# A change to a kernel

A Trainium2 kernel in raw Bass. Each change is traced through the code before it is run; then its result is given, and at the end why.

## The inputs

From the reference program:

~~~python
D_MODEL = 2048
BATCH = 1
SEQ = 256
DEPTH = 2
N_A = DEPTH // 2
N_B = DEPTH - N_A
POOL_WINDOWS = (2, 4, 8, 16)
N_POOL_GROUPS = len(POOL_WINDOWS)
POOL_GROUP = D_MODEL // N_POOL_GROUPS
N_HEADS = 16
QK_NOPE_DIM = 128
QK_ROPE_DIM = 64
QK_DIM = QK_NOPE_DIM + QK_ROPE_DIM
V_DIM = 128
Q_LORA_RANK = 512
KV_LORA_RANK = 512
ROPE_BASE = 10000.0
ATTN_SCALE = 1.0 / math.sqrt(QK_DIM)
Q_BLOCK = 128
FFN_MULT = 256
D_FF = ((8 * D_MODEL + 3 * FFN_MULT - 1) // (3 * FFN_MULT)) * FFN_MULT
NORM_EPS = 1e-6
POS_OFFSET_MAX = 4096
kernel_name = "yoco_pool_mla_hybrid"
_drawn_inputs = setup_inputs
def setup_inputs(seed: int = 0) -> dict:
    key = jax.random.key(seed)
    ks = jax.random.split(key, 24)
    f32 = jnp.float32
    def dense(k, shape, fan_in):
        return jax.random.normal(k, shape, f32) * (fan_in ** -0.5)
    def gain(k, shape):
        return 1.0 + 0.05 * jax.random.normal(k, shape, f32)
    x = jax.random.normal(ks[0], (BATCH, SEQ, D_MODEL), f32)
    positions = (jax.random.randint(ks[1], (BATCH, 1), 0, POS_OFFSET_MAX, dtype=jnp.int32)
                 + jnp.arange(SEQ, dtype=jnp.int32)[None, :])
    return {
        "x": x,
        "positions": positions,
        "pool_norm": gain(ks[2], (N_A, D_MODEL)),
        "pool_w": dense(ks[3], (N_A, N_POOL_GROUPS, POOL_GROUP, POOL_GROUP), POOL_GROUP),
        "pool_scale": gain(ks[4], (N_A, D_MODEL)),
        "kv_in_norm": gain(ks[5], (D_MODEL,)),
        "w_kv_a": dense(ks[6], (D_MODEL, KV_LORA_RANK + QK_ROPE_DIM), D_MODEL),
        "kv_latent_norm": gain(ks[7], (KV_LORA_RANK,)),
        "w_kv_b": dense(ks[8], (KV_LORA_RANK, N_HEADS * (QK_NOPE_DIM + V_DIM)), KV_LORA_RANK),
        "attn_norm": gain(ks[9], (N_B, D_MODEL)),
        "w_q_a": dense(ks[10], (N_B, D_MODEL, Q_LORA_RANK), D_MODEL),
        "q_latent_norm": gain(ks[11], (N_B, Q_LORA_RANK)),
        "w_q_b": dense(ks[12], (N_B, Q_LORA_RANK, N_HEADS * QK_DIM), Q_LORA_RANK),
        "w_o": dense(ks[13], (N_B, N_HEADS * V_DIM, D_MODEL), N_HEADS * V_DIM),
        "ffn_norm": gain(ks[14], (DEPTH, D_MODEL)),
        "w_gate": dense(ks[15], (DEPTH, D_MODEL, D_FF), D_MODEL),
        "w_up": dense(ks[16], (DEPTH, D_MODEL, D_FF), D_MODEL),
        "w_down": dense(ks[17], (DEPTH, D_FF, D_MODEL), D_FF),
        "final_norm": gain(ks[18], (D_MODEL,)),
    }
def setup_inputs(seed=0):
    import zlib
    import numpy as np
    out = dict(_drawn_inputs(seed))
    spreads = {}
    factors = {'kv_in_norm': 5.579, 'kv_latent_norm': 5.946, 'attn_norm': 8.0, 'q_latent_norm': 8.0}
    for name, (base, spread) in spreads.items():
        noise = np.random.default_rng([zlib.crc32(name.encode()), seed]).standard_normal(out[name].shape)
        drawn = base * np.exp(spread * noise) if base else spread * noise
        out[name] = __import__('jax').numpy.asarray(drawn.astype(out[name].dtype))
    for name, factor in factors.items():
        out[name] = (out[name] * factor).astype(out[name].dtype)
    return out
~~~

## The kernel

This version passes the check below. Parts that the changes do not touch are left out, as marked.

~~~python
from contextlib import ExitStack
import numpy as np
import concourse.bass as bass
from concourse import mybir
F32 = mybir.dt.float32
F32R = mybir.dt.float32r
I32 = mybir.dt.int32
ALU = mybir.AluOpType
ACT = mybir.ActivationFunctionType
P = 128
SEQ = 256
D_MODEL = 2048
D_FF = 5632
WINDOWS = (2, 4, 8, 16)
HEADS = 16
NOPE, ROPE, V_DIM = 128, 64, 128
LATENT = 512
ATTN_SCALE = 1.0 / float(np.sqrt(NOPE + ROPE))
EPS = 1e-6
DT = D_MODEL // P
LT = LATENT // P
GROUPS = len(WINDOWS)
GT = DT // GROUPS
PAD = max(WINDOWS)
HG = HEADS // 2
WARM_UP = 8
X_CUTS = (0, 1, 2, 4, 8, 12, 16)
# ... lines 28 to 34 stand in the diff
FH = PASS_TILES[-1]
RING_SLOTS = 8
PLAIN_SLOTS = 3
SPLIT_SLOTS = 4
TILES = 8
KTS = DT // 4
WIDE = 2 * P
COLS = 4 * P
LAST = D_MODEL // COLS
LAST_DT = DT - COLS // P
KPC = 2
LAST_CHUNKS = FH // KPC
Y_CUTS = (0, D_MODEL // 8, D_MODEL * 3 // 8, D_MODEL * 5 // 8, D_MODEL * 13 // 16, D_MODEL)
V_PIECES, A_PIECES = (0, 1, 2), (3, 4)
BODY = RING_SLOTS
C_IDENT = 0
C_MASK = C_IDENT + P
C_FREQ = C_MASK + 2 * P
C_SIGN = C_FREQ + 1
C_COLS = C_SIGN + 1
SPILL = P + PAD
BAND_IN = SPILL + P
B_FIRST, B_SECOND, B_LOW, B_COLS = 0, SEQ, SEQ + P, SEQ + P + PAD
G_POOL, G_SCALE, G_KV, G_ATTN, G_FFN0, G_FFN1, G_FINAL, G_LKV, G_LQ, G_COLS = (
    0, DT, 2 * DT, 3 * DT, 4 * DT, 5 * DT, 6 * DT, 7 * DT, 7 * DT + LT, 7 * DT + 2 * LT)
PRODUCTS = ("P1", "P5", "P6", "P2", "P7", "P3", "P4")
QUARTERS = ("W11", "W12", "W22", "W21")
READS = {"P1": "W11", "P5": "W11", "P6": "W11", "P2": "W21", "P7": "W12", "P3": "W22", "P4": "W21"}
def up_order(q):
    groups = PASS_GROUPS[q]
    seven = [("S", g, r, c) for g in range(groups) for r in PRODUCTS for c in range(2)]
    plain = [("P", p, c) for p in range(PASS_TILES[q] - 2 * groups) for c in range(4)]
    lead, tail = PASS_LEAD[q], PASS_TAIL
    order, mixed, done = plain[:lead], plain[lead:len(plain) - tail], 0
    for k, s in enumerate(seven):
        order.append(s)
        upto = (k + 1) * len(mixed) // len(seven)
        order += mixed[done:upto]
        done = upto
    return order + plain[len(plain) - tail:]
UP_ORDER = [up_order(q) for q in range(PASSES)]
PLAIN_TILES = [t - 2 * g for t, g in zip(PASS_TILES, PASS_GROUPS)]
PLAIN_BEFORE = [sum(PLAIN_TILES[:q]) for q in range(PASSES + 1)]
GROUPS_BEFORE = [sum(PASS_GROUPS[:q]) for q in range(PASSES + 1)]
UPS = [f"up{q}" for q in range(PASSES)]
DOWNS = [f"down{q}" for q in range(PASSES)]
def chunk_plan():
    chunks, tiles, c, t = {}, {}, 0, 0
    ffn = [((f"up{q}", len(UP_ORDER[q]), 2 * PLAIN_TILES[q]), (f"down{q}", 2 * DT, DT)) for q in range(PASSES)]
    first, second = sum(ffn[:LAYER_PASSES], ()), sum(ffn[LAYER_PASSES:], ())
    for name, nc_, nt in (
        ("pool", 2 * GROUPS, DT),
        *first,
        ("qa", 2 * LT, LT), ("kva", 2 * LT, LT), ("kpe", 2, 2),
        ("heads", 4 * HG, 8 * HG), ("wo", 2 * DT, DT),
        *second[:-1], (DOWNS[-1], 2 * LAST_DT, LAST_DT), ("last", LAST_CHUNKS, 2),
    ):
        chunks[name], tiles[name] = c, t
        c, t = c + nc_, t + nt
    chunks["end"] = c
    return chunks, tiles
CHUNK, TILE = chunk_plan()
def up_pass(n):
    for q in range(PASSES):
        if CHUNK[UPS[q]] <= n < CHUNK[DOWNS[q]]:
            return q
    return None
def up_step(n):
    q = up_pass(n)
    return None if q is None else UP_ORDER[q][n - CHUNK[UPS[q]]]
PLAIN_AT = [CHUNK[UPS[q]] + k for q in range(PASSES) for k, s in enumerate(UP_ORDER[q]) if s[0] == "P"]
PLAIN_NO = {n: k for k, n in enumerate(PLAIN_AT)}
GROUP_AT = {(GROUPS_BEFORE[q] + s[1], s[2], s[3]): CHUNK[UPS[q]] + k
            for q in range(PASSES) for k, s in enumerate(UP_ORDER[q]) if s[0] == "S"}
def raw_slot(n):
    s = up_step(n)
    if s is None:
        return n % RING_SLOTS
    if s[0] == "P":
        return RING_SLOTS + PLAIN_NO[n] % PLAIN_SLOTS
# ... lines 115 to 117 left out
def freed_by(g, w, c):
    return GROUP_AT[g, {"W11": "P2", "W12": "P7", "W22": "P3", "W21": "P4"}[w], c]
def wanted_by(g, w, c):
    return GROUP_AT[g, {"W11": "P1", "W12": "P1", "W22": "P5", "W21": "P2"}[w], c]
# ... lines 122 to 139 left out
def load_numbers():
    numbers, count, order = {}, [0] * (RING_SLOTS + PLAIN_SLOTS), []
    for n in range(CHUNK["end"]):
# ... lines 143 to 145 left out
        elif n == CHUNK[UPS[q]]:
# ... lines 147 to 167 left out
def trunk(nc, xT, positions, consts, bands, gains, pool_first, pool_w, w_kv_a, w_k_pe, w_q_a, w_kv_k, w_kv_v, w_q_nope, w_q_pe,
          w_o, w_plain, w_group, w_down_first, w_down_rest, w_last, final_gain, out):
    with ExitStack() as ctx:
# ... lines 171 to 245 left out
        ps = ctx.enter_context(nc.psum_tensor("ps", [P, 8, 512], F32))
# ... lines 247 to 266 left out
        part_copied = sem("part_copied")
        part_summed = sem("part_summed")
        part_gated = sem("part_gated")
        part_product = sem("part_product")
        part_turned = sem("part_turned")
# ... lines 272 to 274 left out
        lo_ready = sem("lo_ready")
# ... lines 276 to 362 left out
        def _(sp):
            def load(n, src, i=None):
# ... lines 365 to 374 left out
                elif before >= 0:
# ... lines 376 to 468 left out
        def _(pe):
# ... lines 470 to 513 left out
                if by_rows:
                    for s in range(2):
                        mm = pe.matmul(ps[:, STATS, SEQ + 2 * s:SEQ + 2 * s + 2], square_sum[:, s * P:(s + 1) * P],
                                       ones[:, 0:2], start=False, stop=(s == 1))
                mm.then_inc(stats_summed, 1)
            pe.wait_ge(ones_ready, 1)
            for _ in range(WARM_UP):
                pe.matmul(ps[:, SCORES, 0:P], ones[:, :], ones[:, :], start=True, stop=True)
            def pool_product(g, half):
                c = 2 * g + half
                for j in range(2):
                    kt = 2 * half + j
                    pe.wait_ge(w_part[c] if c < 2 and j == 0 else landed[c], 16)
                    pe.wait_ge(pool_gained, GT * g + kt + 1)
                    for s in range(2):
                        if kt == 0 and g == 3:
                            pe.wait_ge(z_ready, 2 * (g - 2) + s + 1)
                        mm = pe.matmul(ps[:, product_bank(g, s), :], x_pool[:, GT * g + kt, s * P:(s + 1) * P],
                                       raw[:, c, j * GT * P:(j + 1) * GT * P], start=(kt == 0), stop=(kt == GT - 1))
                mm.then_inc(chunks_used, 1)
            def token_squares():
                pe.wait_ge(quarter_ready, 4)
                for s in range(2):
                    mm = pe.matmul(ps[:, s, 0:2], x_square[:, DT - GT, s * P:(s + 1) * P], ones[:, 0:2],
                                   start=True, stop=True)
                mm.then_inc(stats_summed, 1)
            def mix(g):
                pe.wait_ge(z_ready, 2 * g + 2)
                for j in range(GT):
                    t = GT * g + j
                    if t >= 4 and t not in (12, 13):
                        pe.wait_ge(evacuated, t - 3)
                    bank = mix_bank(t)
                    first_hi, first_lo = (z[:, g % 2, 0, part, j * P:(j + 1) * P] for part in range(2))
                    second_hi, second_lo = (z[:, g % 2, 1, part, j * P:(j + 1) * P] for part in range(2))
                    pe.matmul(ps[:, bank, 0:SEQ], first_hi, band[:, g, B_FIRST:B_FIRST + SEQ], start=True, stop=False)
                    pe.matmul(ps[:, bank, 0:SPILL], first_lo, band[:, g, B_FIRST:B_FIRST + SPILL], start=False,
                              stop=False)
                    pe.matmul(ps[:, bank, 0:PAD], first_hi, band[:, g, B_LOW:B_LOW + PAD], start=False, stop=False)
                    pe.matmul(ps[:, bank, P:SEQ], second_hi, band[:, g, B_SECOND:B_SECOND + P], start=False,
                              stop=False)
                    pe.matmul(ps[:, bank, P:SEQ], second_lo, band[:, g, B_SECOND:B_SECOND + P], start=False,
                              stop=True).then_inc(mixed, 1)
            pool_product(0, 0)
            pool_product(0, 1)
            pool_product(1, 0)
            pool_product(1, 1)
            pool_product(2, 0)
            token_squares()
            pool_product(2, 1)
            pe.wait_ge(band_ready, 3)
            mix(0)
            pool_product(3, 0)
            pe.wait_ge(band_ready, 6)
            mix(1)
            pool_product(3, 1)
            mix(2)
            def plain_chunk(q, k):
                _, p, c = UP_ORDER[q][k]
                n, t, half = CHUNK[UPS[q]] + k, TILE[UPS[q]] + 2 * p + c // 2, c % 2
                pe.wait_ge(lo_ready, made(n))
                if half == 0:
                    bank_free(t)
                for j in range(TILES):
                    kt = half * TILES + j
                    mm = product3(n, j, t % 4, xg[:, kt, :], kt == 0, kt == DT - 1)
                mm.then_inc(chunks_used, 1)
            def group_chunk(q, k):
                _, number, r, c = UP_ORDER[q][k]
                n, g = CHUNK[UPS[q]] + k, GROUPS_BEFORE[q] + number
                s = n % SPLIT_SLOTS
                pe.wait_ge(lo_ready, made(n))
                if c == 0:
                    if r == "P1" and g >= 2:
                        pe.wait_ge(part_product, 4 * (g - 1))
                    elif r == "P5":
                        pe.wait_ge(mix_ready, 4 * (q // LAYER_PASSES + 1))
                        if g >= 1:
                            pe.wait_ge(part_summed, 3 * g)
                    elif r == "P6":
                        pe.wait_ge(part_copied, 3 * g + 1)
                    elif r == "P7":
                        pe.wait_ge(part_copied, 3 * g + 3)
                    elif r == "P3":
                        pe.wait_ge(part_copied, 3 * g + 2)
                    elif r == "P4":
                        pe.wait_ge(part_summed, 3 * g + 2)
                if r in ("P5", "P3"):
                    dst = ps[:, PAIR, 0:WIDE]
                elif r == "P2":
                    dst = ps[:, PAIR, WIDE:]
                else:
                    dst = ps[:, chain_bank(g), 0:WIDE]
                for j in range(KTS):
                    kt = c * KTS + j
                    if r in MIXES:
                        x_hi, x_lo = (mix_hi_lo[:, MIXES.index(r), kt, part, :] for part in range(2))
                    else:
                        first = P if r == "P4" else 0
                        of = kt if r == "P1" else TILES + kt
                        x_hi, x_lo = (xg[:, of, part * SEQ + first:part * SEQ + first + P] for part in range(2))
                    wh, wl = (w[:, s, j * WIDE:(j + 1) * WIDE] for w in (w_hi, w_lo))
                    pe.matmul(dst, x_hi, wh, start=(kt == 0 and r in ("P1", "P5")), stop=False,
                              skip_group_check=True)
                    pe.matmul(dst, x_hi, wl, start=False, stop=False, skip_group_check=True)
                    mm = pe.matmul(dst, x_lo, wh, start=False, stop=(kt == TILES - 1),
                                   skip_group_check=True)
                mm.then_inc(chunks_used, 1)
            def turn_parts(g):
                pe.wait_ge(part_product, 4 * g + 4)
                if g >= 1:
                    pe.wait_ge(group_ready, g)
                else:
                    pe.wait_ge(const_landed, 16)
                for k, at in enumerate((0, 3, 1, 2)):
                    mm = pe.transpose(ps[:, STATS, k * P:(k + 1) * P], part[:, at, P:], const[:, C_IDENT:C_IDENT + P])
                mm.then_inc(part_turned, 1)
            def act_wait(q, kt):
                groups = PASS_GROUPS[q]
                if kt >= 2 * groups:
                    pe.wait_ge(act_ready, PLAIN_BEFORE[q] + kt - 2 * groups + 1)
                elif kt % 2 == 0:
                    pe.wait_ge(group_ready, GROUPS_BEFORE[q] + kt // 2 + 1)
            def ffn(q, xg_before=None, stats=None):
                n0, t0 = CHUNK[UPS[q]], TILE[UPS[q]]
                begin = 0
                if q % LAYER_PASSES == 0:
                    begin = 4
                    if q == 0:
                        first_tiles(n0, t0, xg_before, (0,))
                        mix(GROUPS - 1)
                        first_tiles(n0, t0, xg_before, (1, 2, 3))
                    else:
                        first_tiles(n0, t0, xg_before)
                for k in range(begin, len(UP_ORDER[q])):
                    if stats is not None and k == 5:
                        sum_over_partitions(stats, by_rows=True)
                    g = ended(q, k - 4, "P4")
                    if g is not None:
                        turn_parts(g)
                    if UP_ORDER[q][k][0] == "P":
                        plain_chunk(q, k)
                    else:
                        group_chunk(q, k)
                n0, t0, kts = CHUNK[DOWNS[q]], TILE[DOWNS[q]], PASS_TILES[q] // 2
                if q == PASSES - 1:
                    return
                long_tile(n0, t0, act, kts, each=lambda kt: act_wait(q, kt))
                for d in range(1, 4):
                    long_tile(n0 + 2 * d, t0 + d, act, kts)
                with pe.Fori(0, DT // 4 - 1) as i:
                    for d in range(4):
                        long_tile(n0 + BODY + 2 * d, t0 + 4 + d, act, kts, i, 4)
            ffn(0, 0, 1)
            ffn(1)
            ffn(2)
            for m in range(LT):
                long_tile(CHUNK["qa"] + 2 * m, TILE["qa"] + m, xg, TILES,
                          each=(lambda kt: pe.wait_ge(xg_ready, DT + kt + 1)) if m == 0 else None)
                if m == 0:
                    sum_over_partitions(2)
            for m in range(LT):
                long_tile(CHUNK["kva"] + 2 * m, TILE["kva"] + m, xk, TILES,
                          each=(lambda kt: pe.wait_ge(xg_ready, 2 * DT + kt + 1)) if m == 0 else None)
                if m == 1:
                    sum_over_partitions(3)
            def latent_stats():
                pe.wait_ge(squares_added, squares_before(5))
# ... lines 682 to 885 left out
        def _(sc):
            def split(n, i=None):
# ... lines 888 to 894 left out
                else:
# ... lines 896 to 898 left out
                    elif of == "P6":
                        sc.wait_ge(second_sum, 2 * g + c + 1)
                    elif of == "P7":
                        sc.wait_ge(third_sum[c], 16 * (g + 1))
                    elif of == "P4":
# ... lines 904 to 975 left out
            def plain_act(q, p):
                sc.wait_ge(product_ready, PLAIN_BEFORE[q] + p + 1)
                nc.scalar.activation(act[:, 2 * PASS_GROUPS[q] + p, 0:SEQ], product[:, :], ACT.Copy).then_inc(act_hi, 1)
            def part_copy(q, k, g, at, src):
# ... lines 980 to 982 left out
                nc.scalar.activation(part[:, at, :], src, ACT.Copy).then_inc(part_copied, 1)
            def part_gate(q, g, number, at, minus, s):
                sc.wait_ge(row_rstd_ready, q // LAYER_PASSES + 1)
                sc.wait_ge(part_summed, 3 * g + number)
# ... lines 987 to 1002 left out
            def ffn(q, stats=None):
                for k in range(len(UP_ORDER[q])):
# ... lines 1005 to 1011 left out
                    for at in times(q, k):
# ... lines 1013 to 1030 left out
                        g = ended(q, at - 1, "P2")
# ... lines 1032 to 1255 left out
        def _(ve):
# ... lines 1257 to 1345 left out
            def split_up(n):
# ... lines 1347 to 1353 left out
                elif step[2] == "P5":
# ... lines 1355 to 1367 left out
            def plain_act(q, p):
                f = 2 * PASS_GROUPS[q] + p
# ... lines 1370 to 1372 left out
            def part_sum(q, k, g, copied, at, src):
                ve.wait_ge(chunks_used, done_at(q, k))
                ve.wait_ge(part_copied, 3 * g + copied)
                nc.vector.tensor_tensor(part[:, at, :], src, part[:, at, :], ALU.add).then_inc(part_summed, 1)
# ... lines 1377 to 1402 left out
            def mix_step(q, k):
# ... lines 1404 to 1406 left out
                elif k == 7:
                    corner(q, 6, 0, 1)
                elif k == 8:
                    corner(q, 7, TILES, 1)
                elif k == 9:
                    mix_sum(q, 0, 7, 7, 6, ALU.subtract)
                elif k == 10:
                    mix_sum(q, 1, 6, 4, 6, ALU.subtract)
                elif k == 11:
                    mix_sum(q, 2, 4, 4, 7, ALU.add)
                elif k == 12:
                    mix_low(q, 0)
                elif k == 13:
                    corner(q, 5, TILES, 0)
                elif k == 14:
                    mix_low(q, 1)
                elif k == 15:
                    mix_sum(q, 3, 5, 4, 5, ALU.subtract)
                elif k == 16:
                    mix_low(q, 2)
                elif k == MIX_STEPS - 1:
# ... lines 1428 to 1439 left out
            def ffn(q, stats=None, xg_before=None):
                for k in range(len(UP_ORDER[q])):
# ... lines 1442 to 1446 left out
                    for at in times(q, k):
# ... lines 1448 to 1456 left out
                        g = ended(q, at, "P2")
# ... lines 1458 to 1465 left out
                        g = ended(q, at - 2, "P2")
# ... lines 1467 to 1740 left out
        def _(gp):
# ... lines 1742 to 1798 left out
            def group_sums(q):
                for g in range(GROUPS_BEFORE[q], GROUPS_BEFORE[q + 1]):
# ... lines 1801 to 1803 left out
                    for c in range(2):
                        gp.wait_ge(lo_ready, made(GROUP_AT[g, "P2", c]))
# ... lines 1806 to 1872 left out
def kernel(**inputs):
# ... lines 1874 to 1887 left out
    for q in range(PASSES):
        layer = q // LAYER_PASSES
        for step in UP_ORDER[q]:
            if step[0] == "P":
# ... lines 1892 to 1895 left out
                w = halves[("w_gate", "w_up")[of_up]][layer, part, :, :, starts[q] + 2 * PASS_GROUPS[q] + p]
                plain_rows.append(w.transpose(1, 0, 2).reshape(P, TILES * P))
        for g in range(PASS_GROUPS[q]):
# ... lines 1899 to 1941 left out
~~~

## The check

Each version is built for the chip and then run in the instruction-level simulator with its race detector on. The run must end, and the outputs must be finite and agree with the reference within bounds. A version can fail by a data race, a semaphore race, a deadlock, NaN or inf, wrong values, a read of memory that it has not written, or a refusal by the build. The simulator fills memory that was never written with NaN and refuses most reads of bytes that still belong to an earlier tile.

## Change 1, to the kernel above

~~~diff
--- before.py
+++ after.py
@@ -28,7 +28,7 @@
 PASSES = 6
 LAYER_PASSES = PASSES // 2
 PASS_TILES = (16, 14, 14, 16, 14, 14)
-PASS_GROUPS = (2, 3, 3, 2, 3, 3)
+PASS_GROUPS = (3, 4, 4, 3, 4, 4)
 PASS_LEAD = (24, 4, 4, 24, 4, 4)
 PASS_TAIL = 7
 MIX_STEPS = 18
~~~

### Trace

1. The single hunk changes `PASS_GROUPS` from (2,3,3,2,3,3) to (3,4,4,3,4,4). It feeds `up_order`, `PLAIN_TILES`, `GROUPS_BEFORE`, `CHUNK`, `TILE`, `GROUP_AT` and the ring slots. It also feeds the counts on `part_copied`, `part_summed`, `part_product`, `group_ready`, `mix_ready` and `chunks_used`, the banks `t % 4`, and the indices into `act`.

2. Counts. `PLAIN_TILES` goes from (12,8,8) to (10,6,6) per layer. Plain chunks go from 48,32,32 to 40,24,24. Group chunks, at 14 per group, go from 28,42,42 to 42,56,56.
- `mixed = plain[lead:len(plain) - tail]` was 17,21,21 and is now 40-24-7=9 and 24-4-7=13. No slice is empty or negative.
- `GROUPS_BEFORE` becomes 0,3,7,11,14,18,22.
- `act` tiles per pass stay 2·groups+plain = 16,14,14, so `2 * PASS_GROUPS[q] + p` stays below `FH` or 16 as before.

3. Ring alignment. Up lengths were 76,74,74 and are now 82,80,80.
- Old starts: down0 = 8+76 = 84, up1 116, down1 190, up2 222, down2 296, qa 328. Modulo 8 the downs were 4,6,0, so `n % RING_SLOTS` already ran from unaligned starts.
- New starts: down0 90, up1 122, down1 202, up2 234, down2 314, qa 346. All are 2 mod 8.
- Later stages: qa 8, kva 8, kpe 2, heads 32, wo 32. Old heads began at 346 (2 mod 8) and new heads begin at 364 (4 mod 8). Old up3 was 410 and new up3 is 428.
- New last stage: down3 510, up4 542, down4 622, up5 654, down5 734. `last` starts at 734+24 = 758 (6 mod 8). The old `last` was 410+76+32+74+32+74+24 = 722 (2 mod 8).
- The `Fori` body covers 8 chunks = `BODY` = `RING_SLOTS`, so each slot is constant over trips whatever the start.
- Split slot `n % SPLIT_SLOTS` of `qa` moves from 0 to 2, and that of `heads` from 2 to 0. The printed uses are computed from n. The heads and last code is left out.

4. PSUM banks `t % 4`. Up tiles per pass are 2·plain: 24,16,16 before and 20,12,12 now. All are multiples of 4, so every `TILE[...]` keeps its residue mod 4 and the bank rotation is unchanged.

5. Chain bank reuse. `if r == "P1" and g >= 2: pe.wait_ge(part_product, 4 * (g - 1))` orders group g after the products of g-2. This is consistent with `chain_bank` alternating on the global g, whose definition is left out. Pass starts are now g = 0,3,7,11,14,18, against 0,2,5,8,10,13 before. Both parities occurred before, and the waits use the global g in multiples, so the counts carry over.

6. Interleave, pass 1 or 2: `upto = (k + 1) * 13 // 56`. Plain chunks follow group chunks k = 4,8,12,17,21,…,55, about one per 4.3 group chunks instead of one per 2. In pass 0, `9 // 42` gives one per 4.7, against 17/28 before. Does a tighter spacing close a wait cycle?
- PE runs `turn_parts(g)` at step k where `ended(q, k - 4, "P4")`, waiting `part_product >= 4g+4`.
- Vector and Scalar act at offsets `at`, `at - 1`, `at - 2` after the product ends, with `ve.wait_ge(chunks_used, done_at(q, k))`.
- In pass 1, P4 c1 of the first group is seven-index 13, and the next plain comes after index 17. Four steps later PE has therefore issued P1 c0, c1, P5 c0 and c1 of g+1.
- P5 c0 waits `part_summed >= 3(g+1)`, the third sum of g, only three steps after P4 ends. Previously it came about four to five steps after.
- If Vector issues that sum at step `at` = end of P4, the wait is met. If Vector first reaches `split_up` for a later chunk whose `w_hi`/`w_lo` slot (n % 4) needs `chunks_used` past the blocked PE, a cycle forms.
- The P6 wait `part_copied >= 3g+1` follows P1 by P5's two chunks. Adjacent runs with no plain in between also occur in the old order only up to two or three chunks long.
- The offsets, `times` and the split look-ahead are left out, so the cycle cannot be shown or excluded.

7. Buffer `part` is shared between groups. `turn_parts(g)` reads `part[:, at, P:]` four steps after P4. The first `part_copy` of g+1 follows P1 or P5 of g+1, now ending two or four steps after P4.
- That copy overwrites `part[:, at, :]`, so it must wait on `part_turned`. Lines 980 to 982 hold its waits and are left out.
- The copy needs only chunks that PE issues before or at the turn step. `turn_parts` is issued ahead of chunk k and depends on `part_product`, which comes from gating of g.
- A cycle arises if Scalar queues the copy of g+1 ahead of the gate of g. The denser packing brings these two closer.

8. Tail. The last P4 c1 is followed by the final mixed plain (`upto` reaches 13 or 9 at the last k) and 7 tail chunks. The step k-4 exists, so the last turn is issued. Lead 24 still covers `MIX_STEPS = 18` before P5's `mix_ready` wait.

9. Weighing. Indices, banks and counts are derived from the constant and stay consistent. The riskiest point is the early P5 and `part_copy` of g+1 against group g's sums and turn. On the PE side this is closed by `pe.wait_ge(part_summed, 3 * g)`. A deadlock from queue order is possible but not shown by any printed line. The forecast is a pass, with a deadlock as the main alternative.

Verdict before the run: it passes the check (chance of passing: 57 in 100).

### Result

The version failed with a data race.

~~~text
PsumBankConflict: PSUM bank conflict (core 0): PE WRITE(ps) and the earlier Activation READ(ps) both use PSUM bank 6, partitions 0-31, and nothing orders them: the earlier instruction is Activation instruction #309 and engine PE is only synchronized with Activation instructions through #308.
Prior Instruction I-13432 : ACT Activation wait:S[part_turned]>=5 out=[dt.float32@part_set+512:[[1024, 128], [1, 256]]] in=[dt.float32@ps_set+3072:[[4096, 128], [1, 256]], 0, 1, 0] func=ActivationFunctionType.Copy  update:S[part_copied]++1
Current Instruction I-4132 :  PE Matmult wait:S[lo_ready]>=160 out=[dt.float32@ps_set+3328:[[4096, 128], [1, 256]]] in=[dt.float32r@w_hi_set+3072:[[4096, 128], [1, 256]], dt.float32r@xg_49_set+4096:[[8192, 128], [1, 128]]] start_tensor_calc=False stop_tensor_calc=False tile_size=(128, 128) tile_position=(0, 0) 
~~~

## Trying a fix

The message has Activation read bank 6, columns 0:256 (`PAIR, 0:WIDE`, likely the copy of P5, given `part_turned` 5), while PE writes from column 256 (`PAIR, WIDE:`), so its product is P2. `group_chunk` has no copy wait for P2; only `lo_ready` orders it. With 21 plain chunks over 42, one always fell between P5's last chunk and P2. Now 13 over 56 puts plains after seven-indices 30 and 34, while g=5 has P5 ending at 31 and P2 starting at 34: none between. The new `PASS_GROUPS` set this off. P2 must wait for `part_copied` 3g+2. The same slip is at P3: it writes PAIR after P2 ends at 35 and starts at 38, again with no plain between, and Vector's likely first sum reads P2 there. P3 needs `part_summed` 3g+1.

~~~diff
--- before.py
+++ after.py
@@ -595,6 +595,9 @@
                     elif r == "P7":
                         pe.wait_ge(part_copied, 3 * g + 3)
+                    elif r == "P2":
+                        pe.wait_ge(part_copied, 3 * g + 2)
                     elif r == "P3":
                         pe.wait_ge(part_copied, 3 * g + 2)
+                        pe.wait_ge(part_summed, 3 * g + 1)
                     elif r == "P4":
                         pe.wait_ge(part_summed, 3 * g + 2)
~~~

P2 and P3, too, now wait for the other engine's read of the bank. The risk is a wait cycle. Each new wait lies three chunks after its product ends, as P6's, P7's and P4's existing waits do. In group 3 those already had no plain chunk between, and the run passed them. The assumed order of copies and sums matches the counts at P3, P4 and P7. A later fault in left-out weight slots or final stages may still be hidden. Chance of passing: 77 in 100.

The patched version passed the check.

The run confirms that the patched version passes, though it was not run on a chip. P2's wait cures the race and keeps the new `PASS_GROUPS`. It rules out only the overlap of P2 with the copy of P5, which the shared bank does not allow. P3's new wait was not run alone and rests on a guess that the left-out lines sum P2 first. P3's `part_copied` wait is redundant, since PE has already met a higher count at P7.

## Why change 1 failed

The Trainium skill's "PSUM — Partial Sum Buffer" states that two engines on one bank × quadrant collide even on disjoint columns. In the passing kernel two plain chunks lay between P5 c1 and P2 c0 in every group. That likely put the copy ahead of the split that `lo_ready` covers; those lines are left out. On a chip, an overlap would raise the collision error and corrupt the read (not run).

The trace in hindsight. No step visited bank `PAIR`. Step 4 checked only `t % 4`, and step 5 only `chain_bank`. Step 9 then named the early P5 and `part_copy` of g+1 against group g as the riskiest point, but the race lay within one group. Step 6 saw the tighter spacing but asked only "Does a tighter spacing close a wait cycle?". It did not ask whether denser packing could race.

The printed code showed the gap. The wait list under `if c == 0` names every product except P2, and P3's `part_copied, 3 * g + 2` suggests that Scalar reads the bank after P5. Counting plain chunks between P5 c1 and P2 c0 per group gives 2 before the change, and 1,1,1,1,1,0 for groups 0 to 5 after.

Step 1 lists `mix_ready` among the counts that `PASS_GROUPS` feeds, but its wait is `4 * (q // LAYER_PASSES + 1)`, which does not depend on it. Step 6's "two or three chunks long" is off: old runs were at most two. Step 7's "two or four steps after P4" holds only after the first group of a four-group pass; after the other groups P1 ends two or three steps after P4 and P5 five. The deadlock suspected in steps 6, 7 and 9 did not occur in the patched version, which keeps the same interleave and ran to the end.

To carry over. When a constant changes the spacing of an interleaved schedule in raw Bass, list each matmul into a PSUM bank and quadrant that another engine reads or writes, other columns included, and find what orders the two: a direct wait or a chain of waits through other semaphores. Where only a chain does, follow it again for every group under the new spacing. Distance alone orders nothing; it only shows which groups to look at first.
